# A change to a kernel

A Trainium2 kernel in raw Bass for eight cores. Each change is traced through the code before it is run; then its result is given, and at the end why.

## The inputs

From the reference program:

~~~python
D_MODEL = 1024
BATCH = 8
SEQ = 2048
DEPTH = 1
ATTN_HEADS = 8
QK_NOPE_DIM = 64
QK_ROPE_DIM = 32
QK_HEAD_DIM = QK_NOPE_DIM + QK_ROPE_DIM
V_HEAD_DIM = 64
Q_LORA_RANK = D_MODEL // 4
KV_LORA_RANK = D_MODEL // 8
ROPE_THETA = 10000.0
Q_BLOCK = 128
ATTN_WIDTH = ATTN_HEADS * V_HEAD_DIM
SSM_HEADS = 8
SSM_HEAD_DIM = 64
SSM_INNER = SSM_HEADS * SSM_HEAD_DIM
SSM_GROUPS = 2
SSM_STATE = 128
SSM_CONV = 5
SSM_CHUNK = 128
SSM_CONV_CH = SSM_INNER + 2 * SSM_GROUPS * SSM_STATE
D_MIX = ATTN_WIDTH + SSM_INNER
D_FF = 4 * D_MODEL
EPS = 1e-6
IN_SPLITS = (Q_LORA_RANK, KV_LORA_RANK, QK_ROPE_DIM, SSM_INNER, SSM_CONV_CH, 2 * SSM_HEADS)
IN_WIDTH = Q_LORA_RANK + KV_LORA_RANK + QK_ROPE_DIM + SSM_INNER + SSM_CONV_CH + 2 * SSM_HEADS
def setup_inputs(seed: int = 0) -> dict:
    key = jax.random.key(seed)
    ks = jax.random.split(key, 24)
    f32 = jnp.float32
    def nrm(k, shape, fan_in):
        return jax.random.normal(k, shape, f32) * (fan_in ** -0.5)
    def gain(k, shape):
        return 1.0 + 0.02 * jax.random.normal(k, shape, f32)
    x = jax.random.normal(ks[0], (BATCH, SEQ, D_MODEL), f32)
    positions = (jnp.arange(SEQ, dtype=jnp.int32)[None, :]
                 + jax.random.randint(ks[1], (BATCH, 1), 0, 4096, dtype=jnp.int32))
    a_log_fwd = jnp.log(jax.random.uniform(ks[13], (DEPTH, SSM_HEADS), f32, 1.0, 16.0))
    a_log_bwd = jnp.log(jax.random.uniform(ks[14], (DEPTH, SSM_HEADS), f32, 1.0, 16.0))
    def dt_bias(k):
        dt = jnp.exp(jax.random.uniform(k, (DEPTH, SSM_HEADS), f32, np.log(1e-3), np.log(1e-1)))
        return dt + jnp.log(-jnp.expm1(-dt))
    return {
        'x': x,
        'positions': positions,
        'ln_mix_g': gain(ks[2], (DEPTH, D_MODEL)),
        'w_in': nrm(ks[3], (DEPTH, D_MODEL, IN_WIDTH), D_MODEL),
        'q_a_norm_g': gain(ks[4], (DEPTH, Q_LORA_RANK)),
        'w_uq': nrm(ks[5], (DEPTH, Q_LORA_RANK, ATTN_HEADS * QK_HEAD_DIM), Q_LORA_RANK),
        'kv_a_norm_g': gain(ks[6], (DEPTH, KV_LORA_RANK)),
        'w_ukv': nrm(ks[7], (DEPTH, KV_LORA_RANK, ATTN_HEADS * (QK_NOPE_DIM + V_HEAD_DIM)), KV_LORA_RANK),
        'q_norm_g': gain(ks[8], (DEPTH, QK_HEAD_DIM)),
        'k_norm_g': gain(ks[9], (DEPTH, QK_HEAD_DIM)),
        'attn_out_norm_g': gain(ks[10], (DEPTH, ATTN_WIDTH)),
        'conv_w': nrm(ks[11], (DEPTH, SSM_CONV, 1, SSM_CONV_CH), SSM_CONV),
        'conv_b': 0.02 * jax.random.normal(ks[12], (DEPTH, SSM_CONV_CH), f32),
        'a_log_fwd': a_log_fwd,
        'a_log_bwd': a_log_bwd,
        'dt_bias_fwd': dt_bias(ks[15]),
        'dt_bias_bwd': dt_bias(ks[16]),
        'd_skip': gain(ks[17], (DEPTH, SSM_HEADS)),
        'ssm_norm_g': gain(ks[18], (DEPTH, SSM_INNER)),
        'w_out': nrm(ks[19], (DEPTH, D_MIX, D_MODEL), D_MIX),
        'ln_mlp_g': gain(ks[20], (DEPTH, D_MODEL)),
        'w_mlp_up': nrm(ks[21], (DEPTH, D_MODEL, D_FF), D_MODEL),
        'w_mlp_down': nrm(ks[22], (DEPTH, D_FF, D_MODEL), D_FF),
    }
~~~

## The kernel

This version passes the check below. Parts that the changes do not touch are left out, as marked.

~~~python
import math
from contextlib import ExitStack
import numpy as np
import concourse.bass as bass
import concourse.mybir as mybir
from concourse.bass_utils import run_bass_kernel_spmd
F32 = mybir.dt.float32
BF16 = mybir.dt.bfloat16
I32 = mybir.dt.int32
AF = mybir.ActivationFunctionType
ALU = mybir.AluOpType
AX = mybir.AxisListType
S = 2048
D = 1024
NT = 16
EPS = 1e-6
IN_W = 1968
C_LNMIX, C_LNMLP, C_QA, C_KVA, C_GK, C_GQ, C_GATT, C_GSSM, C_CONVB, C_CONVW, NCOL = 0, 8, 16, 18, 19, 20, 21, 29, 33, 41, 81
B_DTB, B_ALOG, B_DSKIP, B_GQR, B_GKR, B_INVF, NBC = 0, 16, 32, 40, 72, 104, 120
NEG = -30000.0
MAGIC = 12582912.0
TWO_PI = 2.0 * math.pi
C1 = 6.28125
C2 = TWO_PI - C1
def build_nc():
    nc = bass.Bass("TRN2", target_bir_lowering=False)
    x_d = nc.dram_tensor("x", [S, D], F32, kind="ExternalInput").ap()
    pos_d = nc.dram_tensor("pos", [128, NT], I32, kind="ExternalInput").ap()
    pcol_d = nc.dram_tensor("pcol", [128, NCOL], F32, kind="ExternalInput").ap()
    pbc_d = nc.dram_tensor("pbc", [128, NBC], F32, kind="ExternalInput").ap()
    w_in_d = nc.dram_tensor("w_in", [D, IN_W], F32, kind="ExternalInput").ap()
    w_uq_d = nc.dram_tensor("w_uq", [256, 768], F32, kind="ExternalInput").ap()
    w_ukv_d = nc.dram_tensor("w_ukv", [128, 1024], F32, kind="ExternalInput").ap()
    w_out_d = nc.dram_tensor("w_out", [D, D], F32, kind="ExternalInput").ap()
    w_up_d = nc.dram_tensor("w_up", [D, 4096], F32, kind="ExternalInput").ap()
    w_dn_d = nc.dram_tensor("w_dn", [4096, D], F32, kind="ExternalInput").ap()
    out_d = nc.dram_tensor("out", [S, D], F32, kind="ExternalOutput").ap()
    T, A, V, G, Y = nc.tensor, nc.scalar, nc.vector, nc.gpsimd, nc.sync
    with ExitStack() as es:
        sem = lambda name: es.enter_context(nc.semaphore(name))
        sb = lambda name, shape, dt=F32: es.enter_context(nc.sbuf_tensor("s_" + name, shape, dt))
        s_a, s_v, s_g = sem("a_own"), sem("v_own"), sem("g_own")
        own = {"a": 0, "v": 0, "g": 0}
        def a_then(ins):
            own["a"] += 1
            ins.then_inc(s_a, 1)
            A.wait_ge(s_a, own["a"])
        def v_then(ins):
            own["v"] += 1
            ins.then_inc(s_v, 1)
            V.wait_ge(s_v, own["v"])
        def g_then(ins):
            own["g"] += 1
            ins.then_inc(s_g, 1)
            G.wait_ge(s_g, own["g"])
        def bc(ap, n, axis, shape):
            return ap.unsqueeze(axis).to_broadcast(shape)
        pcol = sb("pcol", [128, NCOL])
        pbc = sb("pbc", [128, NBC])
        posi = sb("posi", [128, NT], I32)
        ident_f = sb("ident_f", [128, 128])
        ident_b = sb("ident_b", [128, 128], BF16)
        ones_b = sb("ones_b", [128, 128], BF16)
        ones_f = sb("ones_f", [128, 128])
        epsb = sb("epsb", [128, 1])
        mixA = sb("mixA", [128, 4, S], BF16)
        hT = sb("hT", [128, 8, S], BF16)
        d_par, g_const = sem("d_par"), sem("g_const")
        Y.dma_start(out=pcol[:], in_=pcol_d).then_inc(d_par, 16)
        Y.dma_start(out=pbc[:], in_=pbc_d).then_inc(d_par, 16)
        Y.dma_start(out=posi[:], in_=pos_d).then_inc(d_par, 16)
        PAR = 48
        g_then(G.memset(ident_f[:], 1.0))
        g_then(G.affine_select(out=ident_f[:], in_=ident_f[:], pattern=[[1, 128]], compare_op=ALU.is_equal,
                               fill=0.0, base=0, channel_multiplier=-1))
        G.tensor_copy(ident_b[:], ident_f[:]).then_inc(g_const, 1)
        G.memset(ones_b[:], 1.0).then_inc(g_const, 1)
        G.memset(ones_f[:], 1.0).then_inc(g_const, 1)
        G.memset(epsb[:], EPS).then_inc(g_const, 1)
        CONST = 4
        def tk(t):
            return slice(t * 128, (t + 1) * 128)
        v_QT, a_KT, v_mixE, d_modd = sem("v_QT"), sem("a_KT"), sem("v_mixE"), sem("d_modd")
        with ExitStack() as ph:
            sbp = lambda name, shape, dt=F32: ph.enter_context(nc.sbuf_tensor("s_" + name, shape, dt))
            QT = sbp("QT", [96, 8, S], BF16)
            KT = sbp("KT", [96, 8, S], BF16)
            Vt = sbp("Vt", [128, NT, 8, 65], BF16)
            sincos = sbp("sincos", [128, 2, NT, 16])
            with ExitStack() as ph2:
                sb2 = lambda name, shape, dt=F32: ph2.enter_context(nc.sbuf_tensor("s_" + name, shape, dt))
                ps2 = lambda name, shape, dt=F32: ph2.enter_context(nc.psum_tensor("p_" + name, shape, dt))
                posf = sb2("posf", [128, NT])
                ang = sb2("ang", [128, 2, NT, 16])
                kk = sb2("kk", [128, 2, NT, 16])
                r1 = sb2("r1", [128, 2, NT, 16])
                wA = sb2("wA", [128, 8, 416], BF16)
                wuq = sb2("wuq", [128, 2, 768], BF16)
                wukv = sb2("wukv", [128, 1024], BF16)
                xt = [sb2(f"xt{i}", [128, D]) for i in range(3)]
                xn = [sb2(f"xn{i}", [128, D], BF16) for i in range(2)]
                sq_scr = sb2("sq_scr", [128, D], BF16)
                ssx = sb2("ssx", [128, NT, 2])
                gmix = sb2("gmix", [128, 8, 128])
                cqT = sb2("cqT", [128, 2, 512], BF16)
                ckvT = sb2("ckvT", [128, 512], BF16)
                cn = [sb2(f"cn{i}", [128, 384], BF16) for i in range(2)]
                st = sb2("st", [128, NT, 8])
                scr = sb2("scr2", [128, 512], BF16)
                scrb = sb2("scrb", [128, 416], BF16)
                kpe = sb2("kpe", [128, NT, 32])
                kpr = sb2("kpr", [128, NT, 32])
                scrq = sb2("scrq", [128, 768], BF16)
                ktmp = sb2("ktmp", [128, 4, 16])
                ssh = sb2("ssh", [128, 4, 8])
                qn = sb2("qn", [128, 8, 96])
                qr = sb2("qr", [128, 8, 32])
                qtmp = sb2("qtmp", [128, 4, 8, 16])
                Qtm = [sb2(f"Qtm{i}", [128, 8, 96], BF16) for i in range(2)]
                Ktm = [sb2(f"Ktm{i}", [128, 8, 96], BF16) for i in range(2)]
                ps_trh = ps2("ps_trh", [128, D], BF16)
                psA = ps2("psA", [128, 512])
                ps_t = ps2("ps_t", [128, 1024], BF16)
                psQ = ps2("psQ", [128, 1024])
                psKV = ps2("psKV", [128, 1024])
                ps_t2 = ps2("ps_t2", [128, 1024], BF16)
                v_rope, a_rope = sem("v_rope"), sem("a_rope")
                d_wA, d_wq, d_x = sem("d_wA"), sem("d_wq"), [sem(f"d_x{i}") for i in range(3)]
                a_ss, v_rs, a_xn, p_trh, v_hT = sem("a_ss"), sem("v_rs"), sem("a_xn"), sem("p_trh"), sem("v_hT")
                p_A, a_st, v_cn, v_kpe, g_kpr = sem("p_A"), sem("a_st"), sem("v_cn"), sem("v_kpe"), sem("g_kpr")
                p_cT, a_cT, p_Q, p_KV = sem("p_cT"), sem("a_cT"), sem("p_Q"), sem("p_KV")
                a_sk, a_sq, a_V, v_rk, v_rq = sem("a_sk"), sem("a_sq"), sem("a_V"), sem("v_rk"), sem("v_rq")
                a_rk, v_qn, v_Kn, v_Qn = sem("a_rk"), sem("v_qn"), sem("v_Kn"), sem("v_Qn")
                g_Kr, g_Qr, p_Kt, p_Qt, g_ones = sem("g_Kr"), sem("g_Qr"), sem("p_Kt"), sem("p_Qt"), sem("g_ones")
                def pool_loads():
                    for dc in range(8):
                        G.dma_start(out=wA[:, dc, :], in_=w_in_d[dc * 128:(dc + 1) * 128, 0:416]).then_inc(d_wA, 16)
                    G.dma_start(out=wuq[:], in_=w_uq_d.rearrange("(c p) n -> p c n", p=128)).then_inc(d_wq, 16)
                    G.dma_start(out=wukv[:], in_=w_ukv_d).then_inc(d_wq, 16)
                    for t in range(NT):
                        G.memset(Vt[:, t, :, 64:65], 1.0).then_inc(g_ones, 1)
                def sp1():
                    for t in range(NT):
                        if t >= 3:
                            Y.wait_ge(a_xn, t - 2)
                        Y.dma_start(out=xt[t % 3][:], in_=x_d[tk(t), :]).then_inc(d_x[t % 3], 16)
                def dve_rope():
                    V.wait_ge(d_par, PAR)
                    v_then(V.tensor_copy(posf[:], posi[:]))
                    v_then(V.tensor_tensor(ang[:, 0], bc(pbc[:, B_INVF:B_INVF + 16], NT, 1, [128, NT, 16]),
                                           bc(posf[:], 16, 2, [128, NT, 16]), ALU.mult))
                    v_then(V.tensor_scalar(ang[:, 1], ang[:, 0], math.pi / 2, None, ALU.add))
                    v_then(V.tensor_scalar(kk[:], ang[:], 1.0 / TWO_PI, MAGIC, ALU.mult, ALU.add))
                    v_then(V.tensor_scalar(kk[:], kk[:], MAGIC, None, ALU.subtract))
                    v_then(V.scalar_tensor_tensor(r1[:], kk[:], -C1, ang[:], ALU.mult, ALU.add))
                    v_then(V.scalar_tensor_tensor(r1[:], kk[:], -C2, r1[:], ALU.mult, ALU.add))
                    V.tensor_scalar(r1[:], r1[:], math.pi, -math.pi, ALU.min, ALU.max).then_inc(v_rope, 1)
                    V.tensor_copy(gmix[:], bc(pcol[:, C_LNMIX:C_LNMIX + 8], 128, 2, [128, 8, 128])).then_inc(v_rope, 1)
                def pe1():
                    T.wait_ge(g_const, CONST)
                    for step in range(NT + 9):
# ... lines 162 to 188 left out
                        if 0 <= t < NT:
# ... lines 190 to 192 left out
                            else:
                                T.wait_ge(v_kpe, t)
                            for dc in range(8):
                                ins = T.matmul(psA[:, 0:416], lhsT=hT[:, dc, tk(t)], rhs=wA[:, dc, :], start=dc == 0, stop=dc == 7)
                            ins.then_inc(p_A, 1)
                        t = step - 2
                        if 0 <= t < NT:
                            T.wait_ge(a_xn, t + 1)
                            if t > 0:
                                T.wait_ge(v_hT, t)
                            for dc in range(8):
                                ins = T.transpose(ps_trh[:, dc * 128:(dc + 1) * 128], xn[t % 2][:, dc * 128:(dc + 1) * 128], ident_b[:])
                            ins.then_inc(p_trh, 1)
                        t = step - 7
# ... lines 207 to 224 left out
                def act1():
                    A.wait_ge(v_rope, 1)
                    A.activation(sincos[:], r1[:], AF.Sin).then_inc(a_rope, 1)
                    A.wait_ge(g_const, CONST)
                    for step in range(NT + 9):
                        t = step - 9
                        if 0 <= t < NT:
                            A.wait_ge(p_Kt, t + 1)
                            A.mul(KT[:, :, tk(t)], ps_t2[0:96, :].rearrange("p (h k) -> p h k", k=128), pcol[0:96, C_GK:C_GK + 1]).then_inc(a_KT, 1)
                        t = step - 8
                        if 0 <= t < NT:
                            kv3 = psKV[:].rearrange("p (h d) -> p h d", d=128)
                            A.wait_ge(p_KV, t + 1)
                            if t > 0:
                                A.wait_ge(v_rk, t)
                                A.wait_ge(v_rq, t)
                            A.activation(scr[:, 0:512].rearrange("p (h d) -> p h d", d=64), kv3[:, :, 0:64], AF.Square).then_inc(a_sk, 1)
                            A.activation(scrq[:, 0:768], psQ[:, 0:768], AF.Square).then_inc(a_sq, 1)
                            A.copy(Vt[:, t, :, 0:64], kv3[:, :, 64:128]).then_inc(a_V, 1)
                            A.wait_ge(v_rk, t + 1)
                            A.activation(ssh[:, 1, :], ssh[:, 0, :], AF.Sqrt, bias=epsb[:, 0:1], scale=1.0 / 96)
                            A.wait_ge(v_rq, t + 1)
                            A.activation(ssh[:, 3, :], ssh[:, 2, :], AF.Sqrt, bias=epsb[:, 0:1], scale=1.0 / 96).then_inc(a_rk, 1)
                        t = step - 6
                        if 0 <= t < NT:
                            r4 = t % 4
                            A.wait_ge(p_cT, t + 1)
                            if t >= 4:
                                A.wait_ge(p_KV, t - 3)
                            for c in range(2):
                                A.mul(cqT[:, c, tk(r4)], ps_t[:, c * 128:(c + 1) * 128], pcol[:, C_QA + c:C_QA + c + 1])
                            A.mul(ckvT[:, tk(r4)], ps_t[:, 256:384], pcol[:, C_KVA:C_KVA + 1]).then_inc(a_cT, 1)
                        t = step - 5
                        if 0 <= t < NT:
                            S_ = st[:, t, :]
                            A.wait_ge(p_A, t + 1)
                            A.activation(scrb[:, 0:256], psA[:, 0:256], AF.Square, accum_out=S_[:, 0:1])
                            A.activation(scrb[:, 256:384], psA[:, 256:384], AF.Square, accum_out=S_[:, 1:2])
                            a_then(A.activation(scrb[:, 384:416], psA[:, 384:416], AF.Square, accum_out=S_[:, 2:3]))
                            A.activation(S_[:, 3:4], S_[:, 0:1], AF.Sqrt, bias=epsb[:, 0:1], scale=1.0 / 256)
                            A.activation(S_[:, 4:5], S_[:, 1:2], AF.Sqrt, bias=epsb[:, 0:1], scale=1.0 / 128).then_inc(a_st, 1)
                        t = step - 1
                        if 0 <= t < NT:
                            A.wait_ge(v_rs, t + 1)
                            if t >= 2:
                                A.wait_ge(p_trh, t - 1)
                            A.mul(xn[t % 2][:], xt[t % 3][:], ssx[:, t, 1:2]).then_inc(a_xn, 1)
                        t = step
                        if 0 <= t < NT:
                            A.wait_ge(d_x[t % 3], 16 * (t // 3 + 1))
                            a_then(A.activation(sq_scr[:], xt[t % 3][:], AF.Square, accum_out=ssx[:, t, 0:1]))
                            A.activation(ssx[:, t, 1:2], ssx[:, t, 0:1], AF.Sqrt, bias=epsb[:, 0:1], scale=1.0 / D).then_inc(a_ss, 1)
                def dve1():
                    dve_rope()
                    for step in range(NT + 9):
                        t = step - 9
                        if 0 <= t < NT:
                            V.wait_ge(p_Qt, t + 1)
                            V.tensor_scalar(QT[:, :, tk(t)], ps_t[0:96, :].rearrange("p (h k) -> p h k", k=128), pcol[0:96, C_GQ:C_GQ + 1], None,
                                            ALU.mult).then_inc(v_QT, 1)
                        t = step - 8
                        if 0 <= t < NT:
                            i2 = t % 2
                            q3 = psQ[:, 0:768].rearrange("p (h d) -> p h d", d=96)
                            kv3 = psKV[:].rearrange("p (h d) -> p h d", d=128)
                            rk, rq = ssh[:, 1, :], ssh[:, 3, :]
                            V.wait_ge(a_sk, t + 1)
                            if t > 0:
                                V.wait_ge(a_rk, t)
                            v_then(V.tensor_reduce(ssh[:, 0, :], scr[:, 0:512].rearrange("p (h d) -> p h d", d=64), AX.X, ALU.add))
                            V.tensor_scalar(ssh[:, 0, :], ssh[:, 0, :], st[:, t, 2:3], None, ALU.add).then_inc(v_rk, 1)
                            V.wait_ge(a_sq, t + 1)
                            V.tensor_reduce(ssh[:, 2, :], scrq[:, 0:768].rearrange("p (h d) -> p h d", d=96), AX.X, ALU.add).then_inc(v_rq, 1)
                            V.wait_ge(a_rk, t + 1)
                            if t > 0:
                                V.wait_ge(g_Kr, t)
                                V.wait_ge(g_Qr, t)
                            V.reciprocal(ssh[:, 1, :], ssh[:, 1, :])
                            v_then(V.reciprocal(ssh[:, 3, :], ssh[:, 3, :]))
                            V.tensor_tensor(qn[:], q3, bc(rq, 96, 2, [128, 8, 96]), ALU.mult).then_inc(v_qn, 1)
                            V.wait_ge(a_V, t + 1)
                            if t >= 2:
                                V.wait_ge(p_Qt, t - 1)
                            V.tensor_tensor(Ktm[i2][:, :, 0:64], kv3[:, :, 0:64], bc(rk, 64, 2, [128, 8, 64]), ALU.mult).then_inc(v_Kn, 1)
                            V.wait_ge(v_qn, t + 1)
                            V.tensor_copy(Qtm[i2][:, :, 0:64], qn[:, :, 0:64]).then_inc(v_Qn, 1)
                        t = step - 5
                        if 0 <= t < NT:
                            S_ = st[:, t, :]
                            V.wait_ge(a_st, t + 1)
                            v_then(V.reciprocal(S_[:, 5:7], S_[:, 3:5]))
                            if t >= 2:
                                V.wait_ge(p_cT, t - 1)
                            V.tensor_scalar(cn[t % 2][:, 0:256], psA[:, 0:256], S_[:, 5:6], None, ALU.mult)
                            V.tensor_scalar(cn[t % 2][:, 256:384], psA[:, 256:384], S_[:, 6:7], None, ALU.mult).then_inc(v_cn, 1)
                            V.tensor_tensor(kpe[:, t, :], psA[:, 384:416], pbc[:, B_GKR:B_GKR + 32], ALU.mult).then_inc(v_kpe, 1)
                        t = step - 3
                        if 0 <= t < NT:
                            V.wait_ge(p_trh, t + 1)
                            if t == 0:
                                V.wait_ge(v_rope, 2)
                            V.tensor_tensor(hT[:, :, tk(t)], ps_trh[:].rearrange("p (c k) -> p c k", k=128), gmix[:], ALU.mult).then_inc(v_hT, 1)
                        t = step
                        if 0 <= t < NT:
                            V.wait_ge(a_ss, t + 1)
                            V.reciprocal(ssx[:, t, 1:2], ssx[:, t, 1:2]).then_inc(v_rs, 1)
                def pool1():
                    pool_loads()
                    G.wait_ge(a_rope, 1)
                    for step in range(NT + 9):
                        t = step - 8
                        if 0 <= t < NT:
                            i2 = t % 2
                            rk = ssh[:, 1, :]
                            cs4 = bc(sincos[:, :, t, :], 8, 2, [128, 2, 8, 16])
                            G.wait_ge(v_qn, t + 1)
                            G.wait_ge(g_kpr, t + 1)
                            if t >= 2:
                                G.wait_ge(p_Qt, t - 1)
                            G.tensor_tensor(Ktm[i2][:, :, 64:96], bc(kpr[:, t, :], 8, 1, [128, 8, 32]), bc(rk, 32, 2, [128, 8, 32]),
                                            ALU.mult).then_inc(g_Kr, 1)
                            if t > 0:
                                G.wait_ge(g_Qr, t)
                            g_then(G.tensor_tensor(qr[:], qn[:, :, 64:96], bc(pbc[:, B_GQR:B_GQR + 32], 8, 1, [128, 8, 32]), ALU.mult))
                            G.tensor_tensor(qtmp[:, 0:2], bc(qr[:, :, 0:16], 2, 1, [128, 2, 8, 16]), cs4, ALU.mult)
                            g_then(G.tensor_tensor(qtmp[:, 2:4], bc(qr[:, :, 16:32], 2, 1, [128, 2, 8, 16]), cs4, ALU.mult))
                            G.tensor_tensor(Qtm[i2][:, :, 64:80], qtmp[:, 1], qtmp[:, 2], ALU.subtract)
                            G.tensor_tensor(Qtm[i2][:, :, 80:96], qtmp[:, 3], qtmp[:, 0], ALU.add).then_inc(g_Qr, 1)
                        t = step - 5
                        if 0 <= t < NT:
                            kp = kpe[:, t, :]
                            cs2 = sincos[:, :, t, :]
                            G.wait_ge(v_kpe, t + 1)
                            if t > 0:
                                G.wait_ge(g_kpr, t)
                            G.tensor_tensor(ktmp[:, 0:2, :], bc(kp[:, 0:16], 2, 1, [128, 2, 16]), cs2, ALU.mult)
                            g_then(G.tensor_tensor(ktmp[:, 2:4, :], bc(kp[:, 16:32], 2, 1, [128, 2, 16]), cs2, ALU.mult))
                            G.tensor_tensor(kpr[:, t, 0:16], ktmp[:, 1, :], ktmp[:, 2, :], ALU.subtract)
                            G.tensor_tensor(kpr[:, t, 16:32], ktmp[:, 3, :], ktmp[:, 0, :], ALU.add).then_inc(g_kpr, 1)
                pool1()
                sp1()
                pe1()
                act1()
                dve1()
            with ExitStack() as ph3:
                sb3 = lambda name, shape, dt=F32: ph3.enter_context(nc.sbuf_tensor("s_" + name, shape, dt))
                ps3 = lambda name, shape, dt=F32: ph3.enter_context(nc.psum_tensor("p_" + name, shape, dt))
                NPL, NPT = 4, 6
                ps_l = [ps3(f"ps_l{i}", [128, 512]) for i in range(NPL)]
                ps_o = [ps3(f"ps_o{i}", [65, 512]) for i in range(2)]
                ps_d = ps3("ps_d", [64, 512])
                ps_s = ps3("ps_s", [64, 512])
                PT = [sb3(f"PT{i}", [128, 512], BF16) for i in range(NPT)]
                osb = [sb3(f"osb{i}", [65, 512]) for i in range(2)]
                rden = sb3("rden", [64, 512])
                att = sb3("att", [64, 8, 512])
                sqa = sb3("sqa", [64, 8, 512], BF16)
                rstd_a = sb3("rstd_a", [64, 512])
                modd = sb3("modd", [64, 4, 512], BF16)
                dh = sb3("dh", [65, 2, 512], BF16)
                dtmp = sb3("dtmp", [65, 512])
                p_L, a_E, p_PV, v_osb, v_dh = sem("p_L"), sem("a_E"), sem("p_PV"), sem("v_osb"), sem("v_dh")
                p_d, v_rden, v_att, g_sqa, p_s, a_rs, v_modd = (sem("p_d"), sem("v_rden"), sem("v_att"), sem("g_sqa"), sem("p_s"),
                                                                sem("a_rs"), sem("v_modd"))
                scale = 96 ** -0.5
                N_IT = 4 * 8 * NT
                STEPS = N_IT + 32
                def at(step, first, every, n):
                    k, r = divmod(step - first, every)
                    return k if r == 0 and 0 <= k < n else None
                def qsl(qc):
                    return slice(qc * 512, (qc + 1) * 512)
                def split(i):
                    return i // 128, i // 16 % 8, i % 16
                def pe2():
                    T.wait_ge(v_QT, NT)
                    T.wait_ge(a_KT, NT)
                    T.wait_ge(g_ones, NT)
                    for step in range(STEPS):
                        if step < N_IT:
                            qc, h, kt = split(step)
                            if step >= NPL:
                                T.wait_ge(a_E, step - NPL + 1)
                            T.matmul(ps_l[step % NPL][:], lhsT=KT[:, h, tk(kt)], rhs=QT[:, h, qsl(qc)], start=True, stop=True).then_inc(p_L, 1)
                        i = step - 3
                        if 0 <= i < N_IT:
                            qc, h, kt = split(i)
                            hh = i // NT
                            T.wait_ge(a_E, i + 1)
                            if kt == 0 and hh >= 2:
                                T.wait_ge(v_osb, hh - 1)
                            T.matmul(ps_o[hh % 2][:], lhsT=Vt[:, kt, h, :], rhs=PT[i % NPT][:], start=kt == 0, stop=kt == NT - 1).then_inc(p_PV, 1)
                        hh = at(step, 25, 16, 32)
                        if hh is not None:
                            T.wait_ge(v_dh, hh + 1)
# ... lines 420 to 431 left out
                def act2():
                    A.wait_ge(v_QT, NT)
                    for step in range(STEPS):
# ... lines 435 to 438 left out
                                A.wait_ge(p_PV, i - NPT + 1)
                            A.activation(PT[i % NPT][:], ps_l[i % NPL][:], AF.Exp, scale=scale).then_inc(a_E, 1)
                        qc = at(step, 154, 128, 4)
                        if qc is not None:
                            A.wait_ge(p_s, qc + 1)
                            if qc > 0:
                                A.wait_ge(v_mixE, qc)
                            a_then(A.activation(rstd_a[:], ps_s[:], AF.Ln, bias=epsb[0:64, 0:1], scale=1.0 / 512))
                            A.activation(rstd_a[:], rstd_a[:], AF.Exp, scale=-0.5).then_inc(a_rs, 1)
                def dve2():
                    V.wait_ge(a_KT, NT)
                    for step in range(STEPS):
                        hh = at(step, 19, 16, 32)
                        if hh is not None:
                            V.wait_ge(p_PV, 16 * (hh + 1))
                            V.tensor_copy(osb[hh % 2][:], ps_o[hh % 2][:]).then_inc(v_osb, 1)
                        hh = at(step, 20, 16, 32)
                        if hh is not None:
                            o64 = osb[hh % 2][64:65, :]
                            V.wait_ge(v_osb, hh + 1)
                            if hh > 0:
                                V.wait_ge(p_d, hh)
                            v_then(V.tensor_copy(dh[64:65, 0, :], o64))
                            v_then(V.tensor_copy(dtmp[64:65, :], dh[64:65, 0, :]))
                            V.tensor_tensor(dh[64:65, 1, :], o64, dtmp[64:65, :], ALU.subtract).then_inc(v_dh, 1)
                        hh = at(step, 28, 16, 32)
                        if hh is not None:
                            h = hh % 8
                            V.wait_ge(p_d, hh + 1)
                            V.reciprocal(rden[:], ps_d[:]).then_inc(v_rden, 1)
                            V.wait_ge(v_rden, hh + 1)
                            if hh >= 8:
                                V.wait_ge(g_sqa, hh - 7)
                            V.tensor_tensor(att[:, h, :], osb[hh % 2][0:64, :], rden[:], ALU.mult).then_inc(v_att, 1)
                        qc = at(step, 154, 128, 4)
                        if qc is not None:
                            V.wait_ge(a_rs, qc + 1)
                            if qc > 0:
                                V.wait_ge(d_modd, 16 * qc)
                            for h in range(1, 8, 2):
                                ins = V.scalar_tensor_tensor(modd[:, h // 2, :], att[:, h, :], pcol[0:64, C_GATT + h:C_GATT + h + 1], rstd_a[:],
                                                             ALU.mult, ALU.mult)
                            ins.then_inc(v_modd, 1)
                            for h in range(0, 8, 2):
                                ins = V.scalar_tensor_tensor(mixA[0:64, h // 2, qsl(qc)], att[:, h, :], pcol[0:64, C_GATT + h:C_GATT + h + 1],
                                                             rstd_a[:], ALU.mult, ALU.mult)
                            ins.then_inc(v_mixE, 1)
                def pool2():
                    G.wait_ge(v_QT, NT)
                    G.wait_ge(a_KT, NT)
                    for hh in range(32):
                        h, qc = hh % 8, hh // 8
                        G.wait_ge(v_att, hh + 1)
                        if qc > 0:
                            G.wait_ge(p_s, qc)
                        G.tensor_tensor(sqa[:, h, :], att[:, h, :], att[:, h, :], ALU.mult).then_inc(g_sqa, 1)
                def sp2():
                    for qc in range(4):
                        Y.wait_ge(v_modd, qc + 1)
                        Y.dma_start(out=mixA[64:128, :, qsl(qc)], in_=modd[:]).then_inc(d_modd, 16)
                pe2()
                act2()
                dve2()
                pool2()
                sp2()
        mixS = sb("mixS", [128, 4, S], BF16)
        wo = sb("wo", [128, 8, D], BF16)
        d_wo, v_mixS = sem("d_wo"), sem("v_mixS")
        with ExitStack() as phS:
            sbS = lambda name, shape, dt=F32: phS.enter_context(nc.sbuf_tensor("s_" + name, shape, dt))
            zact = sbS("zact", [128, NT, 512], BF16)
            xbcT = sbS("xbcT", [128, 8, S], BF16)
            xs_tm = sbS("xs_tm", [128, NT, 512], BF16)
            B_tm = sbS("B_tm", [128, NT, 256], BF16)
            dtsb = sbS("dtsb", [128, 2, NT, 8])
            Tm = sbS("Tm", [128, 2, 128])
            nmask = sbS("nmask", [128, 2, 128], BF16)
            dskipI = sbS("dskipI", [128, 8, 128], BF16)
            gssm = sbS("gssm", [128, 4, 128])
            a_bc = sbS("a_bc", [128, 16])
            g_ssd, v_set, a_abc = sem("g_ssd"), sem("v_set"), sem("a_abc")
            a_dt, a_c, v_tr, a_z = sem("a_dt"), sem("a_c"), sem("v_tr"), sem("a_z")
            g_pad = sem("g_pad")
            with ExitStack() as ph4:
                sb4 = lambda name, shape, dt=F32: ph4.enter_context(nc.sbuf_tensor("s_" + name, shape, dt))
                ps4 = lambda name, shape, dt=F32: ph4.enter_context(nc.psum_tensor("p_" + name, shape, dt))
                wB = sb4("wB", [128, 8, 1552], BF16)
                diag = sb4("diag", [128, 5, 8, 128], BF16)
                raw = [sb4(f"raw{i}", [128, S + 4], BF16) for i in range(2)]
                dtx = sb4("dtx", [128, NT, 16])
                psZ = [ps4(f"psZ{i}", [128, 512]) for i in range(2)]
                psDT = ps4("psDT", [128, 512])
                psX = [ps4(f"psX{i}", [128, 512]) for i in range(2)]
                psC = [ps4(f"psC{i}", [128, 512]) for i in range(2)]
                ps_tr4 = ps4("ps_tr4", [128, 1024], BF16)
                d_wBz, d_wBd, d_wBx = sem("d_wBz"), sem("d_wBd"), sem("d_wBx")
                v_diag, p_z, p_dt, v_dt = sem("v_diag"), sem("p_z"), sem("p_dt"), sem("v_dt")
                p_x, v_raw, p_c, p_t4 = sem("p_x"), sem("v_raw"), sem("p_c"), sem("p_t4")
                def pool3():
                    G.wait_ge(v_mixE, 4)
                    G.wait_ge(d_modd, 64)
                    for dc in range(8):
                        G.dma_start(out=wB[:, dc, 0:512], in_=w_in_d[dc * 128:(dc + 1) * 128, 416:928]).then_inc(d_wBz, 16)
                    G.dma_start(out=wB[:, :, 1536:1552], in_=w_in_d[:, 1952:1968].rearrange("(c p) n -> p c n", p=128)).then_inc(d_wBd, 16)
                    for dc in range(8):
                        G.dma_start(out=wB[:, dc, 512:1536], in_=w_in_d[dc * 128:(dc + 1) * 128, 928:1952]).then_inc(d_wBx, 16)
                    for i in range(2):
                        G.memset(raw[i][:, 0:2], 0.0)
                        G.memset(raw[i][:, S + 2:S + 4], 0.0).then_inc(g_pad, 1)
                    g_then(G.memset(Tm[:], 1.0))
                    G.affine_select(out=Tm[:, 0, :], in_=Tm[:, 0, :], pattern=[[1, 128]], compare_op=ALU.is_ge,
                                    fill=0.0, base=0, channel_multiplier=-1).then_inc(g_ssd, 1)
                    G.affine_select(out=Tm[:, 1, :], in_=Tm[:, 1, :], pattern=[[-1, 128]], compare_op=ALU.is_ge,
                                    fill=0.0, base=0, channel_multiplier=1).then_inc(g_ssd, 1)
                    g_then(G.memset(nmask[:], 0.0))
                    G.affine_select(out=nmask[:, 0, :], in_=nmask[:, 0, :], pattern=[[1, 128]], compare_op=ALU.is_ge,
                                    fill=NEG, base=0, channel_multiplier=-1).then_inc(g_ssd, 1)
                    G.affine_select(out=nmask[:, 1, :], in_=nmask[:, 1, :], pattern=[[-1, 128]], compare_op=ALU.is_ge,
                                    fill=NEG, base=0, channel_multiplier=1).then_inc(g_ssd, 1)
                    for h in range(8):
                        G.tensor_scalar(dskipI[:, h, :], ident_b[:], pbc[:, B_DSKIP + h:B_DSKIP + h + 1], None, ALU.mult).then_inc(g_ssd, 1)
                SSDC = 12
                def pe3():
                    T.wait_ge(v_mixE, 4)
                    for t in range(NT):
                        if t == 0:
                            T.wait_ge(d_wBz, 128)
                        if t >= 2:
                            T.wait_ge(a_z, t - 1)
                        for dc in range(8):
                            ins = T.matmul(psZ[t % 2][:], lhsT=hT[:, dc, tk(t)], rhs=wB[:, dc, 0:512], start=dc == 0, stop=dc == 7)
                        ins.then_inc(p_z, 1)
                    for t in range(NT):
                        if t == 0:
                            T.wait_ge(d_wBd, 16)
                        else:
                            T.wait_ge(v_dt, t)
                        for dc in range(8):
                            ins = T.matmul(psDT[:, 0:16], lhsT=hT[:, dc, tk(t)], rhs=wB[:, dc, 1536:1552], start=dc == 0, stop=dc == 7)
                        ins.then_inc(p_dt, 1)
                    T.wait_ge(d_wBx, 128)
                    T.wait_ge(v_diag, 1)
                    for step in range(10):
                        cc = step - 2
                        if 0 <= cc < 6:
                            for half in range(2):
                                T.wait_ge(a_c, 4 * cc + 2 * half + 2)
                                if 2 * cc + half > 0:
                                    T.wait_ge(v_tr, 2 * cc + half)
                                for tl in range(8):
                                    ins = T.transpose(ps_tr4[:, tk(tl)], xbcT[:, cc, tk(half * 8 + tl)], ident_b[:])
                                ins.then_inc(p_t4, 1)
                        cc = step - 1
                        if 0 <= cc < 8:
                            rw = raw[cc % 2]
                            for j in range(4):
                                n = 4 * cc + j
                                if j == 0:
                                    T.wait_ge(v_raw, 4 * cc + 4)
                                    T.wait_ge(g_pad, 2)
                                if n >= 2:
                                    T.wait_ge(a_c, n - 1)
                                for k in range(5):
                                    ins = T.matmul(psC[n % 2][:], lhsT=diag[:, k, cc, :], rhs=rw[:, j * 512 + k:j * 512 + k + 512], start=k == 0, stop=k == 4)
                                ins.then_inc(p_c, 1)
                        cc = step
                        if 0 <= cc < 8:
                            for j in range(4):
                                n = 4 * cc + j
                                if n >= 2:
                                    T.wait_ge(v_raw, n - 1)
                                for dc in range(8):
                                    ins = T.matmul(psX[n % 2][:], lhsT=wB[:, dc, 512 + cc * 128:512 + (cc + 1) * 128],
                                                   rhs=hT[:, dc, j * 512:(j + 1) * 512], start=dc == 0, stop=dc == 7)
                                ins.then_inc(p_x, 1)
                def act3():
                    A.wait_ge(v_mixE, 4)
                    A.wait_ge(d_modd, 64)
                    a_then(A.activation(a_bc[:], pbc[:, B_ALOG:B_ALOG + 16], AF.Exp))
                    A.mul(a_bc[:], a_bc[:], -1.0).then_inc(a_abc, 1)
                    for t in range(NT):
                        A.wait_ge(p_z, t + 1)
                        A.activation(zact[:, t, :], psZ[t % 2][:], AF.Silu).then_inc(a_z, 1)
                    A.wait_ge(v_dt, NT)
                    a_then(A.activation(dtx[:], dtx[:], AF.Exp))
                    A.activation(dtsb[:].rearrange("p d c h -> p c d h"), dtx[:].rearrange("p c (d h) -> p c d h", h=8), AF.Ln, bias=1.0).then_inc(a_dt, 1)
                    for cc in range(8):
                        for j in range(4):
                            n = 4 * cc + j
                            A.wait_ge(p_c, n + 1)
                            A.activation(xbcT[:, cc, j * 512:(j + 1) * 512], psC[n % 2][:], AF.Silu, bias=pcol[:, C_CONVB + cc:C_CONVB + cc + 1]).then_inc(a_c, 1)
                def dve3():
                    V.wait_ge(d_modd, 64)
                    V.tensor_copy(gssm[:], bc(pcol[:, C_GSSM:C_GSSM + 4], 128, 2, [128, 4, 128])).then_inc(v_diag, 1)
                    V.tensor_tensor(diag[:].rearrange("p k c n -> p (k c) n"), bc(ident_b[:], 40, 1, [128, 40, 128]),
                                    bc(pcol[:, C_CONVW:C_CONVW + 40], 128, 2, [128, 40, 128]), ALU.mult).then_inc(v_diag, 1)
                    for t in range(NT):
                        V.wait_ge(p_dt, t + 1)
                        V.tensor_tensor(dtx[:, t, :], psDT[:, 0:16], pbc[:, B_DTB:B_DTB + 16], ALU.add).then_inc(v_dt, 1)
                    V.wait_ge(g_pad, 2)
                    for step in range(10):
                        cc = step - 2
                        if 0 <= cc < 6:
                            for half in range(2):
                                V.wait_ge(p_t4, 2 * cc + half + 1)
                                src = ps_tr4[:].rearrange("p (t k) -> p t k", k=128)
                                if cc < 4:
                                    V.tensor_copy(xs_tm[:, half * 8:(half + 1) * 8, tk(cc)], src).then_inc(v_tr, 1)
                                else:
                                    V.tensor_copy(B_tm[:, half * 8:(half + 1) * 8, tk(cc - 4)], src).then_inc(v_tr, 1)
                        cc = step
                        if 0 <= cc < 8:
                            for j in range(4):
                                n = 4 * cc + j
                                V.wait_ge(p_x, n + 1)
                                if cc >= 2 and j == 0:
                                    V.wait_ge(p_c, 4 * (cc - 1))
                                V.tensor_copy(raw[cc % 2][:, 2 + j * 512:2 + (j + 1) * 512], psX[n % 2][:]).then_inc(v_raw, 1)
                pool3()
                pe3()
                act3()
                dve3()
            with ExitStack() as ph5:
                sb5 = lambda name, shape, dt=F32: ph5.enter_context(nc.sbuf_tensor("s_" + name, shape, dt))
                ps5 = lambda name, shape, dt=F32: ph5.enter_context(nc.psum_tensor("p_" + name, shape, dt))
                da = sb5("da", [128, 2, NT, 8])
                acs = sb5("acs", [128, 2, NT, 8])
                negu = sb5("negu", [128, 2, NT, 8])
                eacs = sb5("eacs", [128, 2, NT, 8])
                wsb = sb5("wsb", [128, 2, NT, 8])
                cdec = sb5("cdec", [128, 2, NT, 8])
                tmp5 = sb5("tmp5", [128, 256])
                ypart = hT[:].bitcast(F32).rearrange("p a (b c) -> p (a b) c", c=512)
                state = [sb5(f"state{d_}", [128, 512]) for d_ in range(2)]
                prevbf = [sb5(f"prevbf{d_}", [128, 512], BF16) for d_ in range(2)]
                Et = [sb5(f"Et{i}", [128, 8, 128], BF16) for i in range(2)]
                Mt = [sb5(f"Mt{i}", [128, 8, 128], BF16) for i in range(2)]
                xsw = [sb5(f"xsw{i}", [128, 512], BF16) for i in range(2)]
                t1s = [sb5(f"t1_{i}", [128, 512]) for i in range(2)]
                yg = sb5("yg", [128, 512])
                ynb = sb5("ynb", [128, 512], BF16)
                scr5 = sb5("scr5", [128, 512], BF16)
                ss5 = sb5("ss5", [128, NT, 4])
                da_hi = sb5("da_hi", [128, 2, NT, 8], BF16)
                da_lo = sb5("da_lo", [128, 2, NT, 8], BF16)
                Tb16 = sb5("Tb16", [128, 2, 128], BF16)
                ps_zz = [ps5(f"ps_zz{i}", [128, 512]) for i in range(4)]
                ps_cbtr = ps5("ps_cbtr", [128, 512])
                ps_tr5 = ps_cbtr[:].bitcast(BF16)
                ps_y = ps5("ps_y", [128, 512])
                ps_st = ps5("ps_st", [128, 512])
                ps_yo = ps5("ps_yo", [128, 512])
                ps_acs, ps_tot = ps_st, ps_yo
                h8 = lambda ap: ap.rearrange("p (h d) -> p h d", d=64)
                fl = lambda a: a[:].rearrange("p d c h -> p (d c h)")
                p_acs, v_acs, a_lndt, a_set5, v_tmp5 = sem("p_acs"), sem("v_acs"), sem("a_lndt"), sem("a_set5"), sem("v_tmp5")
                p_zz, a_Et, p_cb, v_Mt, p_y, a_yp = sem("p_zz"), sem("a_Et"), sem("p_cb"), sem("v_Mt"), sem("p_y"), sem("a_yp")
                g_xsw, p_st, v_st, p_yo, v_t1 = sem("g_xsw"), sem("p_st"), sem("v_st"), sem("p_yo"), sem("v_t1")
                g_prev, g_yadd, a_prev, v_yg, g_yg = sem("g_prev"), sem("g_yadd"), sem("a_prev"), sem("v_yg"), sem("g_yg")
                a_s5, v_s5, a_yn, p_tr5 = sem("a_s5"), sem("v_s5"), sem("a_yn"), sem("p_tr5")
                NU = 2 * NT
                def yo_state(i, c, d_):
                    n = d_ * NT + i
                    T.wait_ge(g_xsw, n + 1)
                    if n > 0:
                        T.wait_ge(v_st, n)
                    for g in range(2):
                        ins = T.matmul(ps_st[:, g * 256:(g + 1) * 256], lhsT=B_tm[:, c, tk(g)], rhs=xsw[c % 2][:, g * 256:(g + 1) * 256], start=True, stop=True)
                    ins.then_inc(p_st, 1)
                    if i > 0:
                        m = d_ * (NT - 1) + i - 1
                        if d_ == 0:
                            T.wait_ge(g_prev, i)
# ... lines 712 to 954 left out
        with ExitStack() as ph6:
            sb6 = lambda name, shape, dt=F32: ph6.enter_context(nc.sbuf_tensor("s_" + name, shape, dt))
            ps6 = lambda name, shape, dt=F32: ph6.enter_context(nc.psum_tensor("p_" + name, shape, dt))
# ... lines 958 to 966 left out
            def sp5():
                Y.wait_ge(v_mixS, NT)
                for t in range(NT):
                    if t >= 2:
                        Y.wait_ge(v_x1, t - 1)
                    Y.dma_start(out=xt6[t % 2][:], in_=x_d[tk(t), :]).then_inc(d_x6[t % 2], 16)
            def pe5():
                T.wait_ge(d_wo, 128)
                T.wait_ge(v_mixS, NT)
                for step in range(NT + 3):
                    t = step - 3
                    if 0 <= t < NT:
                        T.wait_ge(a_xn6, t + 1)
                        if t >= 2:
                            T.wait_ge(v_hT6, t - 1)
                        for dc in range(8):
                            ins = T.transpose(ps_t6[t % 2][:, tk(dc)], xn6[t % 2][:, tk(dc)], ident_b[:])
                        ins.then_inc(p_t6, 1)
                    t = step
# ... lines 986 to 1026 left out
            def pool5():
                G.wait_ge(v_mixS, NT)
                G.dma_start(out=wup0[:], in_=w_up_d[:, 0:512].rearrange("(c p) f -> p c f", p=128)).then_inc(d_wup[0], 16)
                G.dma_start(out=wdn0[:], in_=w_dn_d[0:512, :].rearrange("(c p) n -> p c n", p=128)).then_inc(d_wdn[0], 16)
# ... lines 1031 to 1035 left out
        with ExitStack() as ph7:
            sb7 = lambda name, shape, dt=F32: ph7.enter_context(nc.sbuf_tensor("s_" + name, shape, dt))
            ps7 = lambda name, shape, dt=F32: ph7.enter_context(nc.psum_tensor("p_" + name, shape, dt))
            NFG = 8
# ... lines 1040 to 1065 left out
            def pe6():
                T.wait_ge(v_hT6, NT)
                for fg in range(NFG):
                    sl = fg % 2
                    T.wait_ge(d_wup[sl], 16 * (fg // 2 + 1))
                    for fc in range(4):
                        for tb in range(4):
                            iu = fg * 16 + fc * 4 + tb
                            if iu >= 4:
                                T.wait_ge(a_rl, iu - 3)
                            for dc in range(8):
                                ins = T.matmul(psU[iu % 4][:], lhsT=wup[sl][:, dc, tk(fc)], rhs=hT[:, dc, tb * 512:(tb + 1) * 512], start=dc == 0, stop=dc == 7)
                            ins.then_inc(p_u, 1)
                    T.wait_ge(d_wdn[sl], 16 * (fg // 2 + 1))
# ... lines 1080 to 1090 left out
            def act6():
                A.wait_ge(v_hT6, NT)
                for iu in range(NFG * 16):
                    A.wait_ge(p_u, iu + 1)
                    if iu >= 2:
                        A.wait_ge(g_act, iu - 1)
                    A.activation(rl[iu % 2][:], psU[iu % 4][:], AF.Relu).then_inc(a_rl, 1)
            def dve6():
                for n in range(NFG * 32):
                    t, half = n % 32 // 2, n % 2
                    cs = slice(half * 512, (half + 1) * 512)
                    V.wait_ge(p_dn, n + 1)
                    if n >= 32:
                        V.wait_ge(v_acc, n - 31)
                    V.tensor_tensor(x1[:, t, cs], x1[:, t, cs], psD[n % 4][:], ALU.add).then_inc(v_acc, 1)
            def sp6():
                for t in range(NT):
                    Y.wait_ge(v_acc, 32 * (NFG - 1) + 2 * (t + 1))
                    Y.dma_start(out=out_d[tk(t), :], in_=x1[:, t, :]).then_inc(d_out, 16)
                Y.wait_ge(d_out, 16 * NT)
# ... lines 1111 to 1147 left out
_NC_CACHE = {}
# ... lines 1149 to 1169 left out
~~~

## The check

Each version is built for the chip and then run in the instruction-level simulator with its race detector on. The run must end, and the outputs must be finite and agree with the reference within bounds. A version can fail by a data race, a semaphore race, a deadlock, NaN or inf, wrong values, a read of memory that it has not written, or a refusal by the build. The simulator fills memory that was never written with NaN and refuses most reads of bytes that still belong to an earlier tile.

## Change 1, to the kernel above

~~~diff
--- before.py
+++ after.py
@@ -80,6 +80,8 @@
         CONST = 4
         def tk(t):
             return slice(t * 128, (t + 1) * 128)
+        phW = ExitStack()
+        d_wBz, d_wBd, d_wBx, v_diag = sem("d_wBz"), sem("d_wBd"), sem("d_wBx"), sem("v_diag")
         v_QT, a_KT, v_mixE, d_modd = sem("v_QT"), sem("a_KT"), sem("v_mixE"), sem("d_modd")
         with ExitStack() as ph:
             sbp = lambda name, shape, dt=F32: ph.enter_context(nc.sbuf_tensor("s_" + name, shape, dt))
@@ -366,6 +368,7 @@
                 pe1()
                 act1()
                 dve1()
+            wB = phW.enter_context(nc.sbuf_tensor("s_wB", [128, 8, 1552], BF16, side="right"))
             with ExitStack() as ph3:
                 sb3 = lambda name, shape, dt=F32: ph3.enter_context(nc.sbuf_tensor("s_" + name, shape, dt))
                 ps3 = lambda name, shape, dt=F32: ph3.enter_context(nc.psum_tensor("p_" + name, shape, dt))
@@ -486,6 +489,11 @@
                 def pool2():
                     G.wait_ge(v_QT, NT)
                     G.wait_ge(a_KT, NT)
+                    for dc in range(8):
+                        G.dma_start(out=wB[:, dc, 0:512], in_=w_in_d[dc * 128:(dc + 1) * 128, 416:928]).then_inc(d_wBz, 16)
+                    G.dma_start(out=wB[:, :, 1536:1552], in_=w_in_d[:, 1952:1968].rearrange("(c p) n -> p c n", p=128)).then_inc(d_wBd, 16)
+                    for dc in range(8):
+                        G.dma_start(out=wB[:, dc, 512:1536], in_=w_in_d[dc * 128:(dc + 1) * 128, 928:1952]).then_inc(d_wBx, 16)
                     for hh in range(32):
                         h, qc = hh % 8, hh // 8
                         G.wait_ge(v_att, hh + 1)
@@ -522,7 +530,6 @@
             with ExitStack() as ph4:
                 sb4 = lambda name, shape, dt=F32: ph4.enter_context(nc.sbuf_tensor("s_" + name, shape, dt))
                 ps4 = lambda name, shape, dt=F32: ph4.enter_context(nc.psum_tensor("p_" + name, shape, dt))
-                wB = sb4("wB", [128, 8, 1552], BF16)
                 diag = sb4("diag", [128, 5, 8, 128], BF16)
                 raw = [sb4(f"raw{i}", [128, S + 4], BF16) for i in range(2)]
                 dtx = sb4("dtx", [128, NT, 16])
@@ -531,17 +538,11 @@
                 psX = [ps4(f"psX{i}", [128, 512]) for i in range(2)]
                 psC = [ps4(f"psC{i}", [128, 512]) for i in range(2)]
                 ps_tr4 = ps4("ps_tr4", [128, 1024], BF16)
-                d_wBz, d_wBd, d_wBx = sem("d_wBz"), sem("d_wBd"), sem("d_wBx")
-                v_diag, p_z, p_dt, v_dt = sem("v_diag"), sem("p_z"), sem("p_dt"), sem("v_dt")
+                p_z, p_dt, v_dt = sem("p_z"), sem("p_dt"), sem("v_dt")
                 p_x, v_raw, p_c, p_t4 = sem("p_x"), sem("v_raw"), sem("p_c"), sem("p_t4")
                 def pool3():
                     G.wait_ge(v_mixE, 4)
                     G.wait_ge(d_modd, 64)
-                    for dc in range(8):
-                        G.dma_start(out=wB[:, dc, 0:512], in_=w_in_d[dc * 128:(dc + 1) * 128, 416:928]).then_inc(d_wBz, 16)
-                    G.dma_start(out=wB[:, :, 1536:1552], in_=w_in_d[:, 1952:1968].rearrange("(c p) n -> p c n", p=128)).then_inc(d_wBd, 16)
-                    for dc in range(8):
-                        G.dma_start(out=wB[:, dc, 512:1536], in_=w_in_d[dc * 128:(dc + 1) * 128, 928:1952]).then_inc(d_wBx, 16)
                     for i in range(2):
                         G.memset(raw[i][:, 0:2], 0.0)
                         G.memset(raw[i][:, S + 2:S + 4], 0.0).then_inc(g_pad, 1)
@@ -577,7 +578,7 @@
                             ins = T.matmul(psDT[:, 0:16], lhsT=hT[:, dc, tk(t)], rhs=wB[:, dc, 1536:1552], start=dc == 0, stop=dc == 7)
                         ins.then_inc(p_dt, 1)
                     T.wait_ge(d_wBx, 128)
-                    T.wait_ge(v_diag, 1)
+                    T.wait_ge(v_diag, 2)
                     for step in range(10):
                         cc = step - 2
                         if 0 <= cc < 6:
@@ -629,6 +630,7 @@
                             A.activation(xbcT[:, cc, j * 512:(j + 1) * 512], psC[n % 2][:], AF.Silu, bias=pcol[:, C_CONVB + cc:C_CONVB + cc + 1]).then_inc(a_c, 1)
                 def dve3():
                     V.wait_ge(d_modd, 64)
+                    V.wait_ge(v_mixE, 4)
                     V.tensor_copy(gssm[:], bc(pcol[:, C_GSSM:C_GSSM + 4], 128, 2, [128, 4, 128])).then_inc(v_diag, 1)
                     V.tensor_tensor(diag[:].rearrange("p k c n -> p (k c) n"), bc(ident_b[:], 40, 1, [128, 40, 128]),
                                     bc(pcol[:, C_CONVW:C_CONVW + 40], 128, 2, [128, 40, 128]), ALU.mult).then_inc(v_diag, 1)
@@ -658,6 +660,7 @@
                 pe3()
                 act3()
                 dve3()
+            phW.close()
             with ExitStack() as ph5:
                 sb5 = lambda name, shape, dt=F32: ph5.enter_context(nc.sbuf_tensor("s_" + name, shape, dt))
                 ps5 = lambda name, shape, dt=F32: ph5.enter_context(nc.psum_tensor("p_" + name, shape, dt))
~~~

### Trace

1. Hunks in order.
 - `phW` is a free stack. `d_wBz, d_wBd, d_wBx, v_diag` are created earlier.
 - `wB` [128, 8, 1552] bf16 is allocated with `side="right"` after `ph2` closes and before `ph3` opens.
 - `pool2` gains 17 weight DMAs after its two waits.
 - `ph4` loses its `wB` and the four `sem` calls. `pool3` loses the same 17 DMAs and keeps its two waits.
 - `pe3` waits for `v_diag` 2 instead of 1. `dve3` gains `V.wait_ge(v_mixE, 4)`.
 - `phW.close()` comes after `ph4` and before `ph5`.

2. Semaphores. `sem` always enters `es`, so the count stays the same. 8 DMAs give `d_wBz` 128, one gives `d_wBd` 16, and 8 give `d_wBx` 128, matching the `pe3` waits 128, 16, 128. Each wait is for the full total, so partial DMA completions cannot satisfy one.

3. Space in ph3, bytes per partition.
 - Constants: 324+480+64+512+256+256+512+4 = 2408. With mixA 16384 and hT 32768: 51560.
 - `ph`: 32768+32768+16640+2048 = 84224, reaching 135784.
 - `ph3`: PT 6144, osb 4096, rden 2048, att 16384, sqa 8192, rstd_a 2048, modd 4096, dh 2048, dtmp 2048 = 47104, reaching 182888.
 - wB: 8·1552·2 = 24832. Total 207720, against about 208 KiB.
 - ph4: 51560 + mixS/wo 32768 + phS 80448 + diag/raw/dtx 19472 + wB 24832 = 209080, the same sum as before the change. Both fit.

4. With a top of about 212,800, wB lies at about 188,000. Does it land on live ph2 bytes? `ph2` sums to 65920 and ends at 201704, so wB covers part of scrq, then ktmp, ssh, qn, qr, qtmp, Qtm and Ktm. The DMAs follow `G.wait_ge(v_QT, NT)` and `G.wait_ge(a_KT, NT)`.
 - Qtm, Ktm: their last readers are transposes. V waits `p_Qt` 16 and A waits `p_Kt` 16 before the last increments.
 - scrq: V's reduce gives `v_rq` 16, A waits for it, then issues `a_KT` 16.
 - ssh: its sums go through A to `a_rk`; rk and rq are read by V and G before Ktm and Qtm are filled.
 - qn, qr, qtmp, ktmp: G's last reads end at `g_Qr` 16 and `g_kpr` 16 on G's own queue. Each Q7 core takes its share of instructions in order, so `g_Qr` covers the uncounted subtract before it. The PE waits on `g_Kr`, `g_Qr` and `v_Qn` are in left-out lines that the change does not touch. Closed on the printed chain.

5. Are the moved DMAs legal? Float32 to bf16 casts need the GpSimd queue, as the Trainium skill says of casts during DMA; they are on `G`. Source and destination shapes are unchanged.

6. The left side slides by 24832, so what do diag, raw and dtx now cover? `ph4` starts at 164776: diag to 175016, raw to 183224, dtx to 184248; formerly all were beyond ph3's end. Old tenants: sqa 164456–172648, rstd_a to 174696, modd to 178792, dh to 180840, dtmp to 182888.
 - diag over sqa: the `p_s` matmuls precede `a_rs`, then `v_mixE`. Over rstd_a: its last readers are the even-head V operations counted by `v_mixE` 4, which the new V wait covers. Over modd: `d_modd` 64.
 - raw over modd, dh, dtmp: G's pads follow `v_mixE` 4 and `d_modd` 64; V waited `p_d` 32 before. The added V wait is therefore needed and present; its four increments were issued earlier on V, so it cannot hang.

7. `T.wait_ge(v_diag, 2)`: V increments once for gssm and once for diag, so 2 covers diag. Neither operation depends on PE work behind this wait, so there is no cycle.

8. ph5 after `phW.close()`, from 164776: da to 165800, acs to 166824, up to cdec 170920, tmp5 171944, state 176040, prevbf, Et, Mt 186280, xsw 188328, then t1s to Tb16 198312. Could V write while PE still convolves cc 6 and 7? `dve3` ends having waited `p_x` 32 and `p_c` 24.
 - da covers diag blocks k=0, c 0–3, and tmp5 covers k=3, c 0–3: readers done by `p_c` 16.
 - da_hi, da_lo and Tb16 now cover wB, whose last readers are inside `p_x` 32.
 - acs covers k=0, c 4–7. Its source tile `ps_acs` is a PSUM matmul output, which would put its write after pe3 in PE order. The code for acs, state and Et is left out (dve4, act4, pool4, dve_state). yo_state reads a previous state only under `if i > 0`, which suggests no early state fill. This stays open.

9. Weighing. Every printed new access is ordered. The riskiest is the wB DMA over ph2 scratch, closed by pool2's two waits; next is V's diag write over rstd_a, closed by `V.wait_ge(v_mixE, 4)`. What remains is the unseen start of ph5 and the unfamiliar `side` argument, neither showing a fault. The forecast is a pass.

Verdict before the run: it passes the check (chance of passing: 81 in 100).

### Result

The version passed the check. It also gave the right result on a Trainium2 chip.

## Why change 1 passed

A near version failed with a data race:

~~~text
RaceCondition: Single-core race (core 0)
WRITE(s_diag) without proper synchronization with prior op READ(s_rstd_a) which is DVE instruction #473, but this WRITE is only synchronized with DVE instructions through #469.
Prior Instruction I-6631 : DVE TensorScalarPtr out=[dt.bfloat16@s_mixA_set+7680:[[8192, 64], [1, 512]]] in=[dt.float32@s_att_set+3072:[[4096, 64], [1, 512]], dt.float32@s_pcol_set+27:[[81, 64], [1, 1]], dt.float32@s_rstd_a_set:[[512, 64], [1, 512]]] op0=AluOpType.mult reverse0=False op1=AluOpType.mult reverse1=False apply_transpose=False is_tensor_scalar_addr=False is_scalar_tensor_tensor=True is_tensor_tensor_scan=False negate_second_output=False  update:S[v_mixE]++1
[cut]
~~~

From that version to this one:

~~~diff
--- before.py
+++ after.py
@@ -631,4 +631,5 @@
                 def dve3():
                     V.wait_ge(d_modd, 64)
+                    V.wait_ge(v_mixE, 4)
                     V.tensor_copy(gssm[:], bc(pcol[:, C_GSSM:C_GSSM + 4], 128, 2, [128, 4, 128])).then_inc(v_diag, 1)
                     V.tensor_tensor(diag[:].rearrange("p k c n -> p (k c) n"), bc(ident_b[:], 40, 1, [128, 40, 128]),
~~~

Moving `wB` to the right side of SBUF slides `ph4`'s left-side buffers down by 24832 bytes. By the printed shapes, without padding, `diag` now takes bytes 164776 to 175016. Earlier tenants there were all but the first 320 bytes of `sqa` (to 172648), all of `rstd_a` (172648 to 174696) and the start of `modd`. In the kernel before the change `wB` lay over these bytes, and its DMAs came after `pool3`'s `G.wait_ge(v_mixE, 4)`. `diag` began at 189608, past `ph3`'s end at 182888, so `dve3` needed no such wait.

The near version lacks only `V.wait_ge(v_mixE, 4)` in `dve3`. Its message names the WRITE of `s_diag` against the READ of `s_rstd_a` by DVE #473, which updates `v_mixE`. In `dve2` the odd-head loop ends with `v_modd`, and the four even-head operations follow. `d_modd` at 64 implies four `v_modd` counts, hence coverage through #469. The four even-head operations come next, the last of them #473, and `v_mixE` alone counts them.

The rule comes from the message: queue order on the vector engine did not count as synchronization for this read and the later write. The added wait supplies it. Whether the near version would go wrong on the chip: not run.

The trace in hindsight. The forecast was right. Step 6 decided it: it placed `diag` over `rstd_a`, found the even-head operations as the last readers, and called the added V wait "needed and present". The near version's message confirms that pair. No ordering that the trace claims is shown false. The byte totals 51560, 182888, 207720, 209080, 201704 and 198312 recount correctly. Step 4 ended with "Closed on the printed chain", which overstates it, since it leaned on PE waits in left-out lines, and step 8 left the start of `ph5` open because its code is left out. The simulator pass settles both for the checker, and the build accepted the `side` argument. The right result on the chip is one separate observation.

To carry over. When moving one buffer makes its neighbours slide onto an earlier phase's bytes, recompute their addresses and check that each new writer, even on the last reader's own engine, comes after a wait that covers that reader, directly or through other engines' waits (on the reader's own engine an explicit drain serves too), not one that covers only an earlier one in the same block.
